# A change to a kernel

A Trainium2 kernel in raw Bass. Each change is traced through the code before it is run; then its result is given, and at the end why.

## The inputs

From the reference program:

~~~python
D_MODEL = 1024
BATCH = 1
SEQ = 512
DEPTH = 1
DEC_BATCH = 8
DEC_SEQ = 4
PAST_LEN = 1024
PAGE_SIZE = 128
D_CONV = D_MODEL // 2
CONV_W = 31
N_HEADS = 16
HEAD_DIM = D_MODEL // N_HEADS
N_KV_HEADS = 4
KV_GROUP = N_HEADS // N_KV_HEADS
IDX_HEADS = 8
IDX_DIM = 64
TOPK_MAX = 256
Q_BLOCK = 128
ROPE_THETA = 500000.0
ROPE_FRAC = 4
PEER_HEADS = 8
PEER_NKEYS = 128
PEER_N_EXPERTS = PEER_NKEYS * PEER_NKEYS
PEER_DQ = 128
PEER_TOPK = 16
PEER_BLOCK = 128
ALPHA = (2.0 * DEPTH) ** 0.25
BETA = (8.0 * DEPTH) ** -0.25
LN_EPS = 1e-5
kernel_name = 'gated_conformer_dsa_peer_decoder_step'
_gather_rows = jax.vmap(lambda a, i: jnp.take(a, i, axis=0))
_drawn_inputs = setup_inputs
def setup_inputs(seed: int = 0) -> dict:
    key = jax.random.key(seed)
    ks = jax.random.split(key, 24)
    n_pages = PAST_LEN // PAGE_SIZE
    n_used = DEC_BATCH * n_pages
    n_pool = n_used + max(1, n_used // 4)
    nrm = lambda k, shape: jax.random.normal(k, shape, dtype=jnp.float32)
    sizes, _ = _proj_layout()
    col_scale = jnp.concatenate([jnp.full((s,), sc, dtype=jnp.float32) for s, sc in
                                 zip(sizes, (1.0, 1.0, 1.0, BETA, 1.0, 1.0, 1.0, 1.0, 1.0))])
    page_table = jax.random.permutation(ks[0], n_pool)[:n_used].reshape(DEC_BATCH, n_pages).astype(jnp.int32)
    return {
        'x_prompt': nrm(ks[1], (BATCH, SEQ, D_MODEL)),
        'x_sample': nrm(ks[2], (DEC_BATCH, DEC_SEQ, D_MODEL)),
        'cache_k': nrm(ks[3], (n_pool, PAGE_SIZE, N_KV_HEADS, HEAD_DIM)),
        'cache_v': nrm(ks[4], (n_pool, PAGE_SIZE, N_KV_HEADS, HEAD_DIM)) * BETA,
        'cache_kidx': nrm(ks[5], (n_pool, PAGE_SIZE, IDX_DIM)),
        'state_conv': nrm(ks[6], (DEC_BATCH, CONV_W - 1, D_CONV)) * 0.5,
        'page_table': page_table,
        'w_in': nrm(ks[7], (D_MODEL, sum(sizes))) * D_MODEL ** -0.5 * col_scale,
        'conv_w': nrm(ks[8], (CONV_W, D_CONV)) * CONV_W ** -0.5,
        'conv_b': nrm(ks[9], (D_CONV,)) * 0.01,
        'conv_ln_g': 1.0 + 0.05 * nrm(ks[10], (D_CONV,)),
        'conv_ln_b': 0.01 * nrm(ks[11], (D_CONV,)),
        'w_conv_out': nrm(ks[12], (D_CONV, D_MODEL)) * D_CONV ** -0.5 * BETA,
        'w_out': nrm(ks[13], (D_MODEL, D_MODEL)) * D_MODEL ** -0.5 * BETA,
        'ln1_g': 1.0 + 0.05 * nrm(ks[14], (D_MODEL,)),
        'ln1_b': 0.01 * nrm(ks[15], (D_MODEL,)),
        'peer_w_query': nrm(ks[16], (D_MODEL, PEER_HEADS, PEER_DQ)) * D_MODEL ** -0.5,
        'peer_keys1': nrm(ks[17], (PEER_HEADS, PEER_NKEYS, PEER_DQ // 2)) * (PEER_DQ // 2) ** -0.5,
        'peer_keys2': nrm(ks[18], (PEER_HEADS, PEER_NKEYS, PEER_DQ // 2)) * (PEER_DQ // 2) ** -0.5,
        'peer_u': nrm(ks[19], (PEER_N_EXPERTS, D_MODEL)) * D_MODEL ** -0.5,
        'peer_v': nrm(ks[20], (PEER_N_EXPERTS, D_MODEL)) * BETA,
        'ln2_g': 1.0 + 0.05 * nrm(ks[21], (D_MODEL,)),
        'ln2_b': 0.01 * nrm(ks[22], (D_MODEL,)),
    }
def setup_inputs(seed=0):
    import zlib
    import numpy as np
    out = dict(_drawn_inputs(seed))
    spreads = {}
    factors = {'conv_b': 4.539, 'conv_ln_b': 6.29, 'ln2_b': 5.67}
    for name, (base, spread) in spreads.items():
        noise = np.random.default_rng([zlib.crc32(name.encode()), seed]).standard_normal(out[name].shape)
        drawn = base * np.exp(spread * noise) if base else spread * noise
        out[name] = __import__('jax').numpy.asarray(drawn.astype(out[name].dtype))
    for name, factor in factors.items():
        out[name] = (out[name] * factor).astype(out[name].dtype)
    return out
~~~

## The kernel

This version passes the check below. Parts that the changes do not touch are left out, as marked.

~~~python
from contextlib import ExitStack
import numpy as np
import concourse.bass as bass
from concourse import mybir
F32 = mybir.dt.float32
U32 = mybir.dt.uint32
I32 = mybir.dt.int32
ALU = mybir.AluOpType
ACT = mybir.ActivationFunctionType
AX = mybir.AxisListType
P = 128
D_MODEL = 1024
SEQ = 512
N_TILES = SEQ // P
DEC_BATCH, DEC_SEQ = 8, 4
N_SAMPLE = DEC_BATCH * DEC_SEQ
N_TOKENS = SEQ + N_SAMPLE
PAST_LEN, PAGE = 1024, 128
N_PAGES = PAST_LEN // PAGE
N_POOL = 80
D_CONV, CONV_W = 512, 31
N_HEADS, HEAD_DIM, N_KV = 16, 64, 4
# ... lines 23 to 25 left out
ROPE_THETA, ROPE_DIM = 500000.0, 16
# ... lines 27 to 29 left out
PEER_HEADS, PEER_NKEYS, PEER_DQ, PEER_TOPK = 8, 128, 128, 16
SLOTS = PEER_HEADS * PEER_TOPK
# ... lines 32 to 35 left out
KC = D_MODEL // P
# ... lines 37 to 49 left out
Z_COLS = Z_GA + D_MODEL
N_ROT = (Z_V - Z_Q) // HEAD_DIM
HEAD_AT = [(2 * (i // 8) + i % 2) * KV_GROUP + i // 2 % KV_GROUP for i in range(N_HEADS)]
BLK = 512
N_BLK = Z_COLS // BLK
BLK_REST = Z_COLS - N_BLK * BLK
RING = 4
CONV_PARAMS = CONV_W + 3
QB = 2 * DEC_SEQ
# ... lines 59 to 61 left out
def _build(nc, io, ctx):
# ... lines 63 to 77 left out
    def sb(name, cols, parts=P, dt=F32):
        return ctx.enter_context(nc.sbuf_tensor(name, [parts, cols], dt))
# ... lines 80 to 86 left out
    zt = sb("zt", Z_COLS)
    small = sb("small", 944)
    z_stage_b = sb("z_stage_b", BLK)
# ... lines 90 to 94 left out
    qT = queries[:, 0:2048]
    qiT = queries[:, 2048:3072]
    soft_score = sb("soft_score", 5 * SEQ)
    soft = soft_score[:, 0:2048]
    score = soft_score[:, 2048:2560]
    bias = sb("bias", SEQ)
# ... lines 101 to 104 left out
    uah = sb("uah", U_COLS + 2 * D_MODEL)
    uT = uah[:, 0:U_COLS]
    actT = uah[:, U_COLS:U_COLS + D_MODEL]
    h_t = uah[:, U_COLS + D_MODEL:]
    eidx = sb("eidx", SLOTS, dt=U32)
    gate = sb("gate", SLOTS)
    late = sb("late", 2 * D_MODEL + RING * P + 6 * SLOTS)
    y_v = late[:, 0:1024]
    h_u = late[:, 1024:2048]
    diag = late[:, 2048:2560]
    gelu_a = late[:, 2560:2688]
    dots = late[:, 2688:2816]
    w_v = late[:, 2816:2944]
    e_v = late[:, 2944:3072].bitcast(U32)
    e_u = late[:, 3072:3200].bitcast(U32)
    g_u = late[:, 3200:3328]
    rings = sb("rings", 2 * RING * D_MODEL)
    rope_tmp = soft[:, 0:2 * N_ROT * ROPE_DIM]
    bank = [ctx.enter_context(nc.psum_tensor(f"bank{i}", [P, BLK], F32)) for i in range(4)]
    acc = ctx.enter_context(nc.psum_tensor("acc", [P, D_MODEL], F32))
    wide = ctx.enter_context(nc.psum_tensor("wide", [P, D_MODEL], F32))
    s_bank = bank[0:2]
    t_bank = bank[2:4]
    zs = nc.dram_tensor("z_rows", (N_TILES + 1, P, Z_COLS), F32, kind="Internal").ap()
    att_s = nc.dram_tensor("att_sample", (DEC_BATCH, P, HEAD_DIM), F32, kind="Internal").ap()
# ... lines 130 to 140 stand in the diff
    pk = peer_keys[:, :].rearrange("p (h n) -> p h n", h=PEER_HEADS)
    cp = conv_p[:, :].rearrange("p (c n) -> p c n", c=CC)
    kT3 = kT[0:HEAD_DIM, :].rearrange("p (h n) -> p h n", h=N_KV)
    v3 = vrows[:, :].rearrange("p (t n) -> p t n", t=N_TILES)
    qT3 = qT[0:HEAD_DIM, :].rearrange("p (h n) -> p h n", h=N_HEADS)
    qiT3 = qiT[0:IDX_DIM, :].rearrange("p (h n) -> p h n", h=IDX_HEADS)
    sc2 = soft[:, 0:2 * SEQ].rearrange("p (b n) -> p b n", b=2)
    pt2 = soft[:, 2 * SEQ:4 * SEQ].rearrange("p (b n) -> p b n", b=2)
# ... lines 149 to 152 left out
    aT3 = actT[:, :].rearrange("p (c n) -> p c n", c=KC)
    u_ring = rings[:, 0:RING * D_MODEL].rearrange("p (r n) -> p r n", r=RING)
    v_ring = rings[:, RING * D_MODEL:].rearrange("p (r n) -> p r n", r=RING)
    dg = diag[:, :].rearrange("p (r n) -> p r n", r=RING)
    sk = zt[:, 0:2048].rearrange("p (h s n) -> p h s n", h=PEER_HEADS, s=2)
    cand = zt[:, 2048:4096].rearrange("p (h n) -> p h n", h=PEER_HEADS)
    onehot = qT[:, :].rearrange("p (x n) -> p x n", n=PEER_TOPK)
# ... lines 160 to 184 left out
    g_max = small[:, 96:104]
    g_sum = small[:, 104:112]
    g_inv = small[:, 112:120]
    logits = small[:, 256:384]
    key_bank = [*t_bank, *s_bank]
# ... lines 190 to 204 stand in the diff
    roped = sem("roped")
    rows_out = sem("rows_out")
    v_kept = sem("v_kept")
    transposed = sem("transposed")
    t_copied = sem("t_copied")
# ... lines 210 to 250 left out
    u_in = [sem(f"u_in{k}") for k in range(RING)]
    v_in = [sem(f"v_in{k}") for k in range(RING)]
# ... lines 253 to 289 left out
    smp_k = zt[:, 0:2 * K_COLS].rearrange("p (j n) -> p j n", j=2)
# ... lines 291 to 293 left out
    smp_e = vrows[0:N_SAMPLE, :].rearrange("p (b n) -> p b n", b=DEC_BATCH)
    smp_p = soft_score[:, 0:K_COLS]
    smp_ki = [soft_score[0:IDX_DIM, K_COLS:2 * K_COLS], zt[0:IDX_DIM, 2 * K_COLS:3 * K_COLS]]
    smp_wb = [soft_score[0:N_SAMPLE, 2056 + 32 * i:2088 + 32 * i] for i in range(2)]
# ... lines 298 to 300 left out
    smp_eb = soft_score[0:N_SAMPLE, 2312:2440]
    smp_o = soft_score[:, 2440:2504]
    smp_score = uah[0:N_SAMPLE, 0:K_COLS]
    smp_relu = uah[0:N_SAMPLE, K_COLS:2 * K_COLS]
# ... lines 305 to 309 left out
    smp_choose = queries[0:N_SAMPLE, 2816:3072]
    smp_sel = smp_choose.rearrange("p (b n) -> p b n", b=DEC_BATCH)
    smp_causal = small[0:N_SAMPLE, 168:168 + DEC_SEQ]
    smp_wi = small[0:N_SAMPLE, 160:168]
    smp_stat = small[:, 176:190]
    smp_acc3 = conv_acc[:, 0:CC * N_SAMPLE].rearrange("p (c b n) -> p c b n", c=CC, b=DEC_BATCH)
    smp_acc = conv_acc[:, 0:CC * N_SAMPLE].rearrange("p (c n) -> p c n", c=CC)
    page_s = small[0:1, 192:192 + DEC_BATCH * N_PAGES].bitcast(I32)
    def wait_apart(eng, semaphore, value):
        eng.wait_ge(semaphore, value)
        eng.sem_inc(passed, 1)
    S_T = N_TILES
    block = ctx.enter_context(nc.Block())
# ... lines 323 to 329 stand in the diff
    AT_S_SUM, AT_S_TOPK, AT_S_ATT, AT_S_TAIL = 0.04, 0.28, 0.66, 1.36
    S_IDX_STEP = (AT_S_TOPK - AT_S_SUM) / DEC_BATCH
    S_ATT_STEP = (AT_S_TAIL - AT_S_ATT) / DEC_BATCH
    def tail_at(x, n):
        return x if n == P else AT_S_TAIL + (x - AT_TAIL) * (2.0 - AT_S_TAIL) / (1.0 - AT_TAIL)
    class Strand:
        def __init__(self, pieces):
            self.pieces = pieces
            self.at = next(pieces, None)
        def step(self):
            self.at = next(self.pieces, None)
    def weave(front, slots, upto=None):
        while slots.at is not None or (front.at is not None and (upto is None or front.at < upto)):
            if slots.at is None or (front.at is not None and front.at < slots.at and (upto is None or front.at < upto)):
                front.step()
            else:
                slots.step()
    def nothing():
        return Strand(iter(()))
    @block.sync
    def _(sp):
# ... lines 351 to 365 stand in the diff
            sp.dma_start(rope[0:n, :], io["rope"][t, 0:n, :]).then_inc(z_loaded, 16)
        def norm_loads(t, n, x_rows):
            sp.wait_ge(hu_ready, t + 1)
            sp.dma_start(h_t[0:n, :], x_rows).then_inc(x_in, 16)
            sp.dma_start(ln_gb[0:n], io["ln1"].partition_broadcast(n)).then_inc(x_in, 16)
        def front(t):
            tile_loads(t, P)
            sp.dma_start(causal[:, :], io["causal"][t]).then_inc(z_loaded, 16)
            sp.wait_ge(u_ready, t + 1)
            sp.dma_start(io["conv_prompt"], zt[P - (CONV_W - 1):P, Z_A:Z_A + D_CONV]).then_inc(rows_out, 16)
            sp.wait_ge(roped, t + 1)
            sp.dma_start(io["k_prompt"][t], zt[:, Z_K:Z_K + D_KV]).then_inc(rows_out, 16)
            sp.dma_start(io["v_prompt"][t], zt[:, Z_V:Z_V + D_KV]).then_inc(rows_out, 16)
            sp.dma_start(io["kidx_prompt"][t], zt[:, Z_KI:Z_KI + IDX_DIM]).then_inc(rows_out, 16)
            sp.wait_ge(pv_mm, t * N_HEADS + N_HEADS)
            norm_loads(t, P, io["x_rows"][t])
# ... lines 382 to 386 left out
        def front_sample():
            n = N_SAMPLE
            yield 0.0
            tile_loads(S_T, n)
# ... lines 391 to 395 left out
            for h in range(IDX_HEADS):
                sp.dma_start(smp_wi[h * DEC_SEQ:(h + 1) * DEC_SEQ, :],
                             zs[S_T, 0:n, Z_WI + h].rearrange("(b q) -> q b", q=DEC_SEQ),
                             allow_slow_non_contiguous=True).then_inc(page_in, 16)
            sp.wait_ge(page_in, 16 * 12)
            sp.wait_ge(u_ready, S_T + 1)
            sp.dma_start(io["conv_sample"][:, CONV_W - 1 - DEC_SEQ:, :],
                         zt[0:n, Z_A:Z_A + D_CONV]).then_inc(rows_out, 16)
            sp.dma_start(io["conv_sample"][:, 0:CONV_W - 1 - DEC_SEQ, :],
                         io["state_conv"][:, DEC_SEQ:, :]).then_inc(rows_out, 16)
            sp.wait_ge(roped, S_T + 1)
            sp.dma_start(io["k_sample"], zt[0:n, Z_K:Z_K + D_KV]).then_inc(rows_out, 16)
            sp.dma_start(io["v_sample"], zt[0:n, Z_V:Z_V + D_KV]).then_inc(rows_out, 16)
            sp.dma_start(io["kidx_sample"], zt[0:n, Z_KI:Z_KI + IDX_DIM]).then_inc(rows_out, 16)
            sp.wait_ge(rows_out, 64 * N_TILES + 80)
            sp.wait_ge(t_copied, N_TILES * GROUPS + 5)
            def page(b, j):
                at = b * N_PAGES + j
                return sp.value_load(page_s[0:1, at:at + 1], min_val=0, max_val=N_POOL - 1)
# ... lines 415 to 421 left out
            for b in range(DEC_BATCH):
# ... lines 423 to 434 left out
                sp.dma_start(smp_v[0:DEC_SEQ, N_PAGES, :],
                             zs[S_T, b * DEC_SEQ:(b + 1) * DEC_SEQ, Z_V:Z_V + D_KV]).then_inc(kv_in, 16)
# ... lines 437 to 441 left out
            sp.dma_start(att_s[DEC_BATCH - 1], smp_o).then_inc(s_rows, 16)
            sp.wait_ge(s_rows, 16 * DEC_BATCH + 16)
            for b in range(DEC_BATCH):
                rows = att_s[b].rearrange("(h q) d -> q h d", q=QB)[0:DEC_SEQ]
                dst = zt[b * DEC_SEQ:(b + 1) * DEC_SEQ, Z_Q:Z_Q + D_MODEL].rearrange("q (h d) -> q h d", h=N_HEADS)
# ... lines 447 to 454 stand in the diff
        sample = Strand(front_sample())
        weave(sample, nothing(), 1.0)
        finish(N_TILES - 2, P, (N_TILES - 1) * SLOTS + RING, io["y_prompt"][N_TILES - 2])
        weave(sample, nothing())
        finish(N_TILES - 1, P, N_TILES * SLOTS + RING, io["y_prompt"][N_TILES - 1])
        n = N_SAMPLE
        sp.wait_ge(routed, S_T + 2)
# ... lines 462 to 467 left out
        for k in range(4):
            rows, cols = slice(n * k, n * (k + 1)), slice(Q_SLOTS * k, Q_SLOTS * (k + 1))
            sp.dma_start(e_u[rows, 0:Q_SLOTS], e_s[:, cols]).then_inc(scratch_in, 16)
            sp.dma_start(g_u[rows, 0:Q_SLOTS], g_s[:, cols]).then_inc(scratch_in, 16)
            sp.dma_start(h_u[rows, :], h_s).then_inc(scratch_in, 16)
        finish(S_T, n, N_TILES * SLOTS + Q_SLOTS + RING, io["y_sample"])
        sp.wait_ge(y_stored, 16 * (N_TILES + 2))
        sp.wait_ge(rows_out, 64 * N_TILES + 80)
    @block.gpsimd
    def _(pool):
        for dst in (uT, kT, kiT, vrows):
            nc.gpsimd.memset(dst, 0.0).then_inc(s_zero, 1)
# ... lines 480 to 485 stand in the diff
        pool.dma_start(iota16, io["iota16"]).then_inc(consts_in, 16)
        pool.dma_start(quarter, io["quarter"]).then_inc(consts_in, 16)
        pool.wait_ge(s_zero, 5)
        def keep_values(t):
            pool.wait_ge(z_loaded, 48 * t + 48)
            nc.gpsimd.tensor_copy(v3[:, t, :], zt[:, Z_V:Z_V + D_KV]).then_inc(v_kept, 1)
        def hand_over(u, v):
            if v is not None:
                pool.wait_ge(dotted, v * SLOTS + SLOTS + RING)
                wait_apart(pool, summed, v * SLOTS + RING)
# ... lines 496 to 504 left out
        def fetch(ring, place, table, numbers, s, done):
            offs = bass.IndirectOffsetOnAxis(ap=numbers[:, s:s + 1], axis=0)
            nc.gpsimd.indirect_dma_start(ring[:, place, :], None, table, offs).then_inc(done[place], 16)
        def fetch_u(u, s):
            wait_apart(pool, dotted, u * SLOTS + s + 1)
            fetch(u_ring, s % RING, io["peer_u"], e_u, s, u_in)
        def fetch_v(v, s):
# ... lines 512 to 514 left out
            fetch(v_ring, s % RING, io["peer_v"], e_v, s, v_in)
        def fetches(u, v, n):
            for s in range(n + LAG):
                if u is not None and s < n:
                    fetch_u(u, s)
# ... lines 520 to 535 stand in the diff
        with pool.Fori(1, N_TILES - 1) as t:
            hand_over(t, t - 1)
            for s in range(N_STEPS):
                if s < SLOTS:
                    fetch_u(t, s)
# ... lines 541 to 545 left out
        for s in range(N_STEPS):
# ... lines 547 to 550 left out
            if s == 2:
                pool.wait_ge(routed, S_T + 1)
# ... lines 553 to 558 left out
        for s in range(Q_SLOTS):
            fetch_u(S_T, s)
        pool.wait_ge(dotted, S_T * SLOTS + Q_SLOTS + RING)
        pool.wait_ge(summed, S_T * SLOTS + RING)
        nc.gpsimd.tensor_copy(e_v, e_u).then_inc(ev_ready, 1)
        pool.wait_ge(ev_ready, S_T + 1)
        for s in range(Q_SLOTS):
            fetch_v(S_T, s)
# ... lines 567 to 601 stand in the diff
            nc.scalar.activation(zt[0:n, Z_GC:], zt[0:n, Z_GC:], ACT.Sigmoid).then_inc(gates_ready, 1)
        def copy_group(g, dst, src):
            act.wait_ge(transposed, g + 1)
            nc.scalar.copy(dst, src).then_inc(t_copied, 1)
        def deviation(number, n):
            act.wait_ge(var_ready, number + 1)
            nc.scalar.activation(rstd[0:n, :], mean_var[0:n, 1:2], ACT.Sqrt).then_inc(std_ready, 1)
        def tail(t, n):
# ... lines 610 to 619 left out
            for r in range(2):
                yield tail_at(0.552 + 0.003 * r, n)
                act.wait_ge(m_trans, 2 * t + r + 1)
                nc.scalar.copy(aT3[:, 4 * r:4 * r + 4, 0:n], quarters(t_bank[r])).then_inc(m_copied, 1)
# ... lines 624 to 626 left out
            for r in range(2):
                yield tail_at(0.642 + 0.003 * r, n)
                act.wait_ge(h_trans, 2 * t + r + 1)
                nc.scalar.copy(aT3[:, 4 * r:4 * r + 4, 0:n], quarters(t_bank[r])).then_inc(h_copied, 1)
            for r in range(2):
                yield tail_at(0.675 + 0.023 * r, n)
                act.wait_ge(pq_mm, 2 * t + r + 1)
                nc.scalar.copy(qhT[:, 4 * r:4 * r + 4, 0:n], quarters(s_bank[r])).then_inc(pq_copied, 1)
# ... lines 635 to 645 left out
        def front(t):
            yield 0.0
            gates(t, P)
            here = bass.ds(t * P, P)
            t_view = [b[:, :].rearrange("p (c n) -> p c n", c=4) for b in t_bank]
            yield 0.025
            copy_group(t * GROUPS, kT3[:, :, here], t_view[0][0:HEAD_DIM])
            copy_group(t * GROUPS + 1, kiT[0:IDX_DIM, here], t_bank[1][0:IDX_DIM, 0:P])
            for g in range(2):
                yield 0.03
                copy_group(t * GROUPS + 2 + g, qiT3[:, 4 * g:4 * g + 4, :], t_view[g % 2][0:IDX_DIM])
            for g in range(4):
                yield 0.035 + 0.002 * g
                copy_group(t * GROUPS + 4 + g, qT3[:, 4 * g:4 * g + 4, :], t_view[g % 2][0:HEAD_DIM])
            chain.link(nc.scalar.copy(uT3[:, :, 0:CONV_W - 1], uT3[:, :, P:P + CONV_W - 1]))
            chain.restart()
            copy_group(t * GROUPS + 8, uT3[:, :, CONV_W - 1:], t_view[0])
            for h in range(IDX_HEADS):
                yield AT_IDX + 0.005 * h + 0.001
                act.wait_ge(idx_mm, t * IDX_HEADS + h + 1)
                if h >= 2:
                    act.wait_ge(idx_used, t * IDX_HEADS + h - 1)
                nc.scalar.activation(sc2[:, h % 2, :], s_bank[h % 2][:, :], ACT.Relu).then_inc(idx_relu, 1)
            def exp(h):
                act.wait_ge(maxed, t * N_HEADS + h + 1)
                nc.scalar.activation(sc2[:, h % 2, :], sc2[:, h % 2, :], ACT.Exp, bias=neg_max[:, h:h + 1],
                                     scale=ATT_SCALE, accum_out=row_sum[:, HEAD_AT[h]:HEAD_AT[h] + 1]).then_inc(exped, 1)
            yield AT_ATT
            exp(0)
            for h in range(N_HEADS):
                if h + 1 < N_HEADS:
                    yield AT_ATT + (h + 1) * HEAD_STEP
                    exp(h + 1)
                yield AT_ATT + (h + 1.05) * HEAD_STEP
                act.wait_ge(p_trans, t * N_HEADS + h + 1)
                if h >= 2:
                    act.wait_ge(pv_mm, t * N_HEADS + h - 1)
                nc.scalar.copy(pt2[:, h % 2, :], t_bank[h % 2][:, :]).then_inc(p_copied, 1)
            yield from tail(t, P)
        def front_sample():
# ... lines 686 to 704 left out
            act.sem_inc(s_idx_mm, 2)
            act.sem_inc(s_idx_sum, 2)
            act.sem_inc(s_pv, 1)
            act.sem_inc(s_idx_relu, 1)
            act.sem_inc(s_o, 1)
            act.sem_inc(s_rows, 16)
            qi_all = smp_qiT.rearrange("p (h n) -> p h n", h=IDX_HEADS)
            for b in range(DEC_BATCH):
# ... lines 713 to 716 left out
                nc.scalar.copy(smp_qi[b % 2], qi_all[:, :, new]).then_inc(s_new, 1)
# ... lines 718 to 724 left out
            for b in range(DEC_BATCH):
                new = slice(b * DEC_SEQ, (b + 1) * DEC_SEQ)
                at = AT_S_ATT + b * S_ATT_STEP
                yield at
                act.wait_ge(s_pv, b + 1)
                for half in range(2):
                    rows = slice(HEAD_DIM * half, HEAD_DIM * (half + 1))
                    nc.scalar.copy(smp_qbd[rows, :, 32 * half:32 * half + 32].rearrange("p j (h q) -> p j h q", q=QB),
                                   smp_qall[rows, :, :, b * DEC_SEQ:b * DEC_SEQ + QB])
                nc.scalar.copy(smp_eb, smp_e[:, b, :])
                nc.scalar.copy(smp_k[:, :, PAST_LEN:], smp_knew[:, :, new]).then_inc(s_qbd, 1)
                yield at + 0.45 * S_ATT_STEP
                act.wait_ge(s_max, b + 1)
                pieces = ((s_bank[0][:, :], 0), (s_bank[1][:, :], BLK), (t_bank[0][:, 0:DEC_SEQ], 2 * BLK))
                for j, (src, col) in enumerate(pieces):
                    last = nc.scalar.activation(smp_p[:, col:col + src.shape[1]], src, ACT.Exp, bias=smp_stat[:, 4:5],
                                                scale=ATT_SCALE, accum_out=smp_stat[:, 5 + j:6 + j])
                last.then_inc(s_exp, 1)
                for j, (src, lo, hi) in enumerate(((t_bank[1], 0, 4), (wide[:, 0:BLK], 4, 8))):
                    yield at + (0.6 + 0.05 * j) * S_ATT_STEP
                    act.wait_ge(s_pt, b * 3 + j + 1)
                    nc.scalar.copy(smp_pt[:, lo:hi, :], src[:, :].rearrange("p (t n) -> p t n", t=4)).then_inc(s_ptc, 1)
                act.wait_ge(s_pt, b * 3 + 3)
                nc.scalar.copy(smp_pt[0:DEC_SEQ, 8, :], wide[0:DEC_SEQ, BLK:BLK + P]).then_inc(s_ptc, 1)
            yield from tail(S_T, n)
        def hand_over(u, v, n=SLOTS, total=None):
            if v is not None:
                act.wait_ge(dotted, v * SLOTS + SLOTS + RING if total is None else total)
                nc.scalar.activation(gelu_a[:, 0:n], dots[:, 0:n], ACT.Gelu).then_inc(gelued, 1)
            if u is not None:
# ... lines 755 to 757 left out
                nc.scalar.copy(h_u, h_t).then_inc(hu_ready, 1)
            if v is not None:
                act.wait_ge(weighted, v + 1)
        def diagonals(v, n, lag, m, weights_id):
            for s in range(n):
                yield (s + lag - 1) / N_STEPS
                act.wait_ge(summed, v * SLOTS + s + 1)
                nc.scalar.activation(dg[:, s % RING, 0:m], weights_id, ACT.Copy,
                                     scale=w_v[:, s:s + 1]).then_inc(diag_ready, 1)
        def finish(v, n):
            act.wait_ge(var2_ready, v + 1)
# ... lines 769 to 777 stand in the diff
            finish(t - 1, P)
        hand_over(N_TILES - 1, N_TILES - 2)
        sample = Strand(front_sample())
        weave(sample, Strand(diagonals(N_TILES - 2, SLOTS, LAG, P, ident[:, :])), 1.0)
        finish(N_TILES - 2, P)
        hand_over(None, N_TILES - 1)
        weave(sample, Strand(1 + x for x in diagonals(N_TILES - 1, SLOTS, 0, P, ident[:, :])))
        finish(N_TILES - 1, P)
        hand_over(None, S_T, Q_SLOTS, S_T * SLOTS + Q_SLOTS + RING)
        weave(nothing(), Strand(diagonals(S_T, Q_SLOTS, 0, N_SAMPLE, quarter)))
        finish(S_T, N_SAMPLE)
# ... lines 789 to 802 stand in the diff
                project(i, r, BLK)
# ... lines 804 to 811 stand in the diff
                if g >= 2:
                    pe.wait_ge(z_copied_b, g - 1)
                for c in range(KC):
                    if c == KC // 2:
                        yield (g + 0.5) / N_GROUPS_B
# ... lines 817 to 822 stand in the diff
            last.then_inc(transposed, 1)
        def product(dst, n, lhs, rhs, chunks, done, lo, hi):
            for half in range(2):
                for c in range(chunks):
                    yield lo + (hi - lo) * (half * chunks + c) / (2 * chunks)
                    last = nc.tensor.matmul(dst[0:n, half * BLK:(half + 1) * BLK], lhs[:, c, 0:n],
                                            rhs[:, c, half * BLK:(half + 1) * BLK], start=(c == 0),
                                            stop=(c == chunks - 1))
# ... lines 831 to 837 left out
        def tail(t, n):
# ... lines 839 to 856 left out
            halves(zt[:, Z_GC:Z_GC + D_MODEL], n, m_trans)
            yield tail_at(0.558, n)
            pe.wait_ge(m_copied, 2 * t + 2)
            yield from product(wide, n, aT3, wou, KC, out_mm, tail_at(0.56, n), tail_at(0.618, n))
# ... lines 861 to 865 left out
            for r in range(2):
                for h in range(4):
                    yield tail_at(0.65 + 0.006 * (4 * r + h), n)
                    for c in range(KC):
                        col = (4 * r + h) * PEER_DQ
# ... lines 871 to 875 left out
            for j in range(4):
                rows = slice(64 * (j % 2), 64 * (j % 2) + 64)
# ... lines 878 to 882 left out
        def front(t):
# ... lines 884 to 938 left out
        def front_sample():
# ... lines 940 to 942 left out
            pe.wait_ge(roped, S_T + 1)
# ... lines 944 to 977 left out
            for b in range(DEC_BATCH):
                at = AT_S_ATT + b * S_ATT_STEP
# ... lines 980 to 983 left out
                for i, (dst, _, col, width) in enumerate(spans):
# ... lines 985 to 988 left out
                    for j in range(2):
                        last = nc.tensor.matmul(dst[64 * j:64 * j + 64, 0:width], smp_qbd[:, j, :],
                                                smp_k[:, j, col:col + width], start=False, stop=(j == 1),
                                                skip_group_check=True)
                last.then_inc(s_qk, 1)
                yield at + 0.5 * S_ATT_STEP
                pe.wait_ge(s_exp, b + 1)
                for dst, lo in ((t_bank[1], 0), (wide, 4)):
                    for j in range(4):
                        last = nc.tensor.transpose(dst[:, j * P:(j + 1) * P], smp_p[:, (lo + j) * P:(lo + j + 1) * P],
                                                   ident[:, :])
                    last.then_inc(s_pt, 1)
                nc.tensor.transpose(wide[0:DEC_SEQ, BLK:BLK + P], smp_p[:, PAST_LEN:], ident[:, :]).then_inc(s_pt, 1)
                yield at + 0.7 * S_ATT_STEP
# ... lines 1003 to 1005 left out
                for j in range(N_PAGES + 1):
                    rows = P if j < N_PAGES else DEC_SEQ
                    last = nc.tensor.matmul(wide[:, BLK:BLK + D_KV], smp_pt[0:rows, j, :], smp_v[0:rows, j, :],
                                            start=(j == 0), stop=(j == N_PAGES))
                last.then_inc(s_pv, 1)
            yield from tail(S_T, n)
        def experts(v, n, lag, m):
            for s in range(n):
                yield (s + lag) / N_STEPS
                if s == 0:
                    pe.wait_ge(acc_taken, v + 1)
                    for half in range(2):
                        nc.tensor.matmul(acc[0:m, half * BLK:(half + 1) * BLK], zero[:, 0:m], wou[:, half, 0:BLK],
                                         start=True, stop=False, skip_group_check=True)
                pe.wait_ge(v_in[s % RING], v * (16 * SLOTS // RING) + s // RING * 16 + 16)
                pe.wait_ge(diag_ready, v * SLOTS + s + 1)
                for half in range(2):
                    last = nc.tensor.matmul(acc[0:m, half * BLK:(half + 1) * BLK], dg[:, s % RING, 0:m],
                                            v_ring[:, s % RING, half * BLK:(half + 1) * BLK], start=False,
                                            stop=False, skip_group_check=True)
                last.then_inc(summed, 1)
        pe.sem_inc(summed, RING)
# ... lines 1028 to 1034 stand in the diff
        weave(sample, Strand(experts(N_TILES - 2, SLOTS, LAG, P)), 1.0)
        weave(sample, Strand(1 + x for x in experts(N_TILES - 1, SLOTS, 0, P)))
        weave(nothing(), Strand(experts(S_T, Q_SLOTS, 0, N_SAMPLE)))
    @block.vector
    def _(dve):
        chain = Chain(dve, dve_chain)
        V = nc.vector
        def rotate(t, n):
            dve.wait_ge(z_loaded, 48 * t + 48)
            dve.wait_ge(sig_b, t + 1)
            V.tensor_tensor(zt[0:n, Z_A:Z_A + D_CONV], zt[0:n, Z_A:Z_A + D_CONV], zt[0:n, Z_B:Z_B + D_CONV],
                            ALU.mult).then_inc(u_ready, 1)
            x = zt[0:n, Z_Q:Z_V].rearrange("p (h d) -> p h d", d=HEAD_DIM)[:, :, 0:ROPE_DIM]
            half = ROPE_DIM // 2
# ... lines 1049 to 1051 left out
            sin = [rope[0:n, ROPE_DIM + half * k:ROPE_DIM + half * (k + 1)].unsqueeze(1).to_broadcast([n, N_ROT, half])
                   for k in range(2)]
            V.tensor_tensor(with_cos, x, cos, ALU.mult)
            V.tensor_tensor(with_sin[:, :, 0:half], x[:, :, half:], sin[0], ALU.mult)
            chain.link(V.tensor_tensor(with_sin[:, :, half:], x[:, :, 0:half], sin[1], ALU.mult))
            V.tensor_tensor(x, with_cos, with_sin, ALU.add).then_inc(roped, 1)
        def take_top(values, rounds, lo, hi):
            top = top8[0:values.shape[0], :]
            for k in range(rounds):
                yield lo + (hi - lo) * k / rounds
                chain.link(V.max(top, values))
                if k % 2 == 0 and values.shape[1] > BLK:
                    yield lo + (hi - lo) * (k + 0.5) / rounds
                chain.link(V.match_replace(values, top, values, TAKEN))
        def norm(dst, src, n, width, number, second=False):
            st, mv, rs = (f_stats, f_mean_var, f_rstd) if second else (stats, mean_var, rstd)
            k = width // BLK
            for i in range(k):
                m = chain.mark(V.bn_stats(st[0:n, 6 * i:6 * i + 6], src[0:n, i * BLK:(i + 1) * BLK]))
# ... lines 1071 to 1077 left out
        def tail(t, n):
# ... lines 1079 to 1115 left out
            for hd in range(PEER_HEADS):
                yield tail_at(0.84 + 0.01 * hd, n)
                s, lo = cand[0:n, hd, :], PEER_TOPK * hd
# ... lines 1119 to 1156 left out
        def front(t):
# ... lines 1158 to 1207 left out
        def front_sample():
# ... lines 1209 to 1243 left out
            for b in range(DEC_BATCH):
# ... lines 1245 to 1257 left out
                for g in range(N_KV):
                    rows = slice(32 * g, 32 * g + 32)
# ... lines 1260 to 1266 left out
        def keep_h(v, m):
            V.tensor_scalar(y_v[0:m, :], h_u[0:m, :], ALPHA, None, ALU.mult).then_inc(hu_read, 1)
        def weigh(v, n):
# ... lines 1270 to 1272 left out
            dve.wait_ge(summed, v * SLOTS + RING)
            V.tensor_tensor(w_v[:, 0:n], gelu_a[:, 0:n], g_u[:, 0:n], ALU.mult).then_inc(weighted, 1)
        def products(u, n):
            for s in range(n):
# ... lines 1277 to 1279 left out
                dve.wait_ge(u_in[s % RING], u * (16 * SLOTS // RING) + s // RING * 16 + 16)
# ... lines 1281 to 1283 left out
        def finish(v, n, total):
# ... lines 1285 to 1287 left out
            V.tensor_tensor(y, y_v[0:n, :], acc[0:n, :], ALU.add).then_inc(acc_taken, 1)
# ... lines 1289 to 1294 left out
        dve.sem_inc(dotted, RING)
        dve.sem_inc(acc_taken, 1)
        dve.sem_inc(routed, 1)
# ... lines 1298 to 1302 left out
        with dve.Fori(1, N_TILES - 1) as t:
            keep_h(t - 1, P)
            weigh(t - 1, SLOTS)
            weave(Strand(front(t + 1)), Strand(products(t, SLOTS)))
            finish(t - 1, P, t * SLOTS + RING)
        keep_h(N_TILES - 2, P)
        weigh(N_TILES - 2, SLOTS)
        sample = Strand(front_sample())
        weave(sample, Strand(products(N_TILES - 1, SLOTS)), 1.0)
        finish(N_TILES - 2, P, (N_TILES - 1) * SLOTS + RING)
        keep_h(N_TILES - 1, P)
        weigh(N_TILES - 1, SLOTS)
        weave(sample, nothing())
        finish(N_TILES - 1, P, N_TILES * SLOTS + RING)
        dve.wait_ge(scratch_in, 16 * 20)
        weave(nothing(), Strand(products(S_T, Q_SLOTS)))
        keep_h(S_T, N_SAMPLE)
        weigh(S_T, Q_SLOTS)
        finish(S_T, N_SAMPLE, S_T * SLOTS + Q_SLOTS + RING)
def _rope_tables():
    half = ROPE_DIM // 2
    inv = np.power(np.float32(ROPE_THETA), -np.arange(half, dtype=np.float32) / np.float32(half)).astype(np.float32)
    pos = np.zeros((N_TILES + 1, P), np.float32)
    pos[:N_TILES] = np.arange(SEQ).reshape(N_TILES, P)
    pos[N_TILES, :N_SAMPLE] = PAST_LEN + np.arange(N_SAMPLE) % DEC_SEQ
    angle = (pos[:, :, None] * inv).astype(np.float32)
    cos, sin = np.cos(angle), np.sin(angle)
    return np.concatenate([cos, cos, -sin, sin], -1).astype(np.float32)
def kernel(**inputs):
    import concourse.bacc as bacc
    from concourse.bass_utils import run_bass_kernel_spmd
    a = {k: np.asarray(v) for k, v in inputs.items()}
    f = np.float32
    def chunks(w):
        c = w.shape[0] // P
        return np.ascontiguousarray(w.reshape(c, P, -1).transpose(1, 0, 2).reshape(P, -1))
# ... lines 1339 to 1345 stand in the diff
    qi0 = v0 + D_KV
    ki0 = qi0 + IDX_HEADS * IDX_DIM
    wi0 = ki0 + IDX_DIM
    w = a["w_in"]
    q_cols = [w[:, q0 + h * HEAD_DIM:q0 + (h + 1) * HEAD_DIM] for h in HEAD_AT]
    w = np.concatenate([w[:, :q0], *q_cols, w[:, k0:v0], w[:, qi0:wi0], w[:, v0:qi0], w[:, wi0:]], 1)
    wb = w[:, :N_BLK * BLK].reshape(KC, P, N_BLK, BLK).transpose(2, 1, 0, 3)
    conv_params = np.concatenate([a["conv_w"], a["conv_b"][None], a["conv_ln_g"][None], a["conv_ln_b"][None]], 0).T
    keys = np.concatenate([a["peer_keys1"].transpose(2, 0, 1), a["peer_keys2"].transpose(2, 0, 1)], 0)
    state = np.zeros((DEC_BATCH, CONV_W - 1 + DEC_SEQ, D_CONV), f)
    state[:, :CONV_W - 1] = a["state_conv"]
    query, key = np.arange(SEQ).reshape(N_TILES, P, 1), np.arange(SEQ)
    causal = np.where(key <= query, f(0), f(MASKED)).astype(f)
    n = np.arange(N_SAMPLE)
    causal_sample = np.where(np.arange(DEC_SEQ)[None] <= (n % DEC_SEQ)[:, None], f(0), f(MASKED)).astype(f)
# ... lines 1361 to 1369 stand in the diff
        "w_conv_out": chunks(a["w_conv_out"]),
        "w_out": chunks(a["w_out"]),
        "w_query": chunks(a["peer_w_query"].reshape(D_MODEL, -1)),
        "peer_keys": np.ascontiguousarray(keys.reshape(P, -1)),
        "conv_params": chunks(np.ascontiguousarray(conv_params)),
        "ln1": np.stack([a["ln1_g"], a["ln1_b"]]),
        "ln2": np.stack([a["ln2_g"], a["ln2_b"]]),
# ... lines 1377 to 1379 left out
        "spread": np.ascontiguousarray(spread.reshape(N_SAMPLE, -1)),
        "choose": np.ascontiguousarray(choose.reshape(N_SAMPLE, -1)),
        "ident": np.eye(P, dtype=f),
        "iota16": np.tile(np.arange(PEER_TOPK, dtype=f), (P, 1)),
        "quarter": np.tile(np.eye(N_SAMPLE, dtype=f), (4, 1)),
        "page_table": a["page_table"].reshape(1, -1),
        "state_T": chunks(np.ascontiguousarray(state.transpose(2, 0, 1).reshape(D_CONV, -1))),
        "state_conv": a["state_conv"],
        "cache_kT": np.ascontiguousarray(
            a["cache_k"].reshape(N_POOL, PAGE, 2, P).transpose(0, 3, 2, 1).reshape(N_POOL, P, -1)),
        "cache_v": a["cache_v"].reshape(N_POOL, PAGE, D_KV),
        "kidx_T": np.ascontiguousarray(a["cache_kidx"].transpose(0, 2, 1)),
# ... lines 1392 to 1394 left out
    outputs = {
        "y_prompt": (N_TILES, P, D_MODEL),
        "y_sample": (N_SAMPLE, D_MODEL),
# ... lines 1398 to 1401 left out
        "k_sample": (N_SAMPLE, D_KV),
        "v_sample": (N_SAMPLE, D_KV),
        "kidx_sample": (N_SAMPLE, IDX_DIM),
# ... lines 1405 to 1407 left out
    io = {}
    for name, array in arrays.items():
        io[name] = nc.dram_tensor(name, array.shape, mybir.dt.from_np(array.dtype), kind="ExternalInput").ap()
    for name, shape in outputs.items():
        io[name] = nc.dram_tensor(name, shape, F32, kind="ExternalOutput").ap()
# ... lines 1413 to 1426 left out
~~~

## The check

Each version is built for the chip and then run in the instruction-level simulator with its race detector on. The run must end, and the outputs must be finite and agree with the reference within bounds. A version can fail by a data race, a semaphore race, a deadlock, NaN or inf, wrong values, a read of memory that it has not written, or a refusal by the build. The simulator fills memory that was never written with NaN and refuses most reads of bytes that still belong to an earlier tile. The race detector takes semaphore waits and drains, with what follows from them, as order. Queue order serves between TensorE's matmuls and transposes, except in the row-tile case below; on another engine it does not order a compute instruction's write after an earlier compute instruction's read, whatever the distance. It also counts as data races, when nothing orders them, two engines on one PSUM bank and 32-partition quadrant, reads included; two matmuls from different row tiles of one tiling mode into one bank and quadrant; and two Pool instructions in which different Q7 cores both read or both write the same 16 partitions, the cores being counted from each operand's start partition. A wait on an engine's compute instruction covers its earlier compute instructions. Most reads of SBUF or PSUM bytes last written under another tensor's name are refused, padding included.

## Change 1, to the kernel above

~~~diff
--- before.py
+++ after.py
@@ -130,11 +130,13 @@
     e_s = nc.dram_tensor("e_sample", (N_SAMPLE, SLOTS), U32, kind="Internal").ap()
     g_s = nc.dram_tensor("g_sample", (N_SAMPLE, SLOTS), F32, kind="Internal").ap()
     h_s = nc.dram_tensor("h_sample", (N_SAMPLE, D_MODEL), F32, kind="Internal").ap()
-    N_A = P + N_SAMPLE
-    xT_a = zt[:, 0:KC * N_A].rearrange("p (c n) -> p c n", c=KC)
-    xT_b = late[:, 0:KC * (SEQ - P)].rearrange("p (c n) -> p c n", c=KC)
+    xT_a = zt[:, 0:KC * P].rearrange("p (c n) -> p c n", c=KC)
+    xT_b = late[:, 0:2 * KC * P].rearrange("p (c n) -> p c n", c=KC)
+    xT_c = [y_v.rearrange("p (c n) -> p c n", c=KC),
+            diag[:, 0:KC * N_SAMPLE].rearrange("p (c n) -> p c n", c=KC)]
+    w_halves = rings[:, RING * D_MODEL:].rearrange("p (r c n) -> p r c n", r=2, c=KC // 2)
     w_ring = rings[:, :].rearrange("p (r c n) -> p r c n", r=2, c=KC)
-    z_stage = qT.rearrange("p (s n) -> p s n", s=4)
+    z_stage = qT[:, 0:2 * BLK].rearrange("p (s n) -> p s n", s=2)
     wco = w_conv_out[:, :].rearrange("p (c n) -> p c n", c=CC)
     wou = w_out[:, :].rearrange("p (c n) -> p c n", c=KC)
     wqu = w_query[:, :].rearrange("p (c n) -> p c n", c=KC)
@@ -190,15 +192,22 @@
     def sem(name):
         return ctx.enter_context(nc.semaphore(name))
     xT_in = sem("xT_in")
+    xT_b_in = sem("xT_b_in")
+    xT_c_in = sem("xT_c_in")
     w_in = [sem("w_in0"), sem("w_in1")]
     w_in_b = [sem("w_in_b0"), sem("w_in_b1")]
+    w_in_c = [sem("w_in_c0"), sem("w_in_c1")]
     consts_in = sem("consts_in")
     projected = sem("projected")
     z_copied = sem("z_copied")
-    z_stored = [sem(f"z_stored{k}") for k in range(4)]
+    z_stored = [sem(f"z_stored{k}") for k in range(2)]
     projected_b = sem("projected_b")
     z_copied_b = sem("z_copied_b")
     z_stored_b = sem("z_stored_b")
+    projected_c = sem("projected_c")
+    z_copied_c = sem("z_copied_c")
+    z_stored_c = sem("z_stored_c")
+    half_used = sem("half_used")
     z_loaded = sem("z_loaded")
     sig_b = sem("sig_b")
     u_ready = sem("u_ready")
@@ -323,7 +332,8 @@
     GROUPS = 9
     LAG = 6
     N_STEPS = SLOTS + LAG
-    N_GROUPS_B = 3 * (N_BLK + 1)
+    N_GROUPS_B = 2 * (N_BLK + 1)
+    HALF_EVERY = SLOTS // (2 * N_BLK + 2)
     Q_SLOTS = SLOTS // 4
     AT_IDX, AT_TOPK, AT_ATT, AT_TAIL, AT_PEER = 0.05, 0.09, 0.20, 0.48, 0.71
     HEAD_STEP = (AT_TAIL - AT_ATT) / N_HEADS
@@ -351,15 +361,15 @@
         sp.dma_start(xT_a, io["xT_a"]).then_inc(xT_in, 16)
         for r in range(2):
             sp.dma_start(w_ring[:, r], io["w_in"][r]).then_inc(w_in[r], 16)
-        sp.dma_start(xT_b, io["xT_b"]).then_inc(xT_in, 16)
         with sp.Fori(1, N_BLK // 2) as i:
             for r in range(2):
-                sp.wait_ge(projected, (i * 2 + (r - 1)) * 2)
+                sp.wait_ge(projected, i * 2 + (r - 1))
                 sp.dma_start(w_ring[:, r], io["w_in"][i * 2 + r]).then_inc(w_in[r], 16)
-        sp.wait_ge(projected, (N_BLK - 1) * 2)
+        sp.wait_ge(projected, N_BLK - 1)
         sp.dma_start(w_ring[:, 0, :, 0:BLK_REST], io["w_in_rest"]).then_inc(w_in[0], 16)
-        for k in range(4):
-            sp.wait_ge(z_stored[k], 16 * (N_BLK // 2 + 1) + 16 * (k < 2))
+        sp.dma_start(xT_b, io["xT_b"]).then_inc(xT_b_in, 16)
+        for k in range(2):
+            sp.wait_ge(z_stored[k], 16 * (N_BLK // 2 + 1) + 16 * (k < 1))
         def tile_loads(t, n):
             sp.wait_ge(routed, t + 1)
             sp.dma_start(zt[0:n, :], zs[t, 0:n, :]).then_inc(z_loaded, 16)
@@ -447,8 +457,12 @@
                 sp.dma_start(dst, rows).then_inc(scratch_in, 16)
             norm_loads(S_T, n, io["x_rows"][S_T, 0:n, :])
         front(0)
+        sp.wait_ge(projected_b, N_GROUPS_B)
+        for j in range(2):
+            sp.dma_start(xT_c[j], io[f"xT_c{j}"]).then_inc(xT_c_in, 16)
         sp.wait_ge(z_stored_b, 16 * N_GROUPS_B)
         front(1)
+        sp.wait_ge(z_stored_c, 16 * N_GROUPS_B)
         with sp.Fori(1, N_TILES - 1) as t:
             front(t + 1)
             finish(t - 1, P, t * SLOTS + RING, io["y_prompt"][t - 1])
@@ -480,6 +494,7 @@
         nc.gpsimd.memset(zero, 0.0).then_inc(s_zero, 1)
         for s_ in (eu_ready, gu_ready):
             pool.sem_inc(s_, 1)
+        pool.wait_ge(w_in[1], 16)
         for dst, src in ((ident, "ident"), (conv_p, "conv_params"), (w_conv_out, "w_conv_out"), (w_out, "w_out"),
                          (w_query, "w_query"), (peer_keys, "peer_keys")):
             pool.dma_start(dst[:, :], io[src]).then_inc(consts_in, 16)
@@ -520,16 +535,32 @@
                 if v is not None and s >= LAG:
                     fetch_v(v, s - LAG)
         keep_values(0)
-        pool.wait_ge(projected, 2 * (N_BLK + 1))
+        pool.wait_ge(projected, N_BLK + 1)
         for i in range(N_BLK + 1):
             if i >= 2:
-                pool.wait_ge(projected_b, 3 * (i - 1))
+                pool.wait_ge(projected_b, 2 * (i - 1))
             dst, src = (w_ring[:, i % 2], io["w_in"][i]) if i < N_BLK else (w_ring[:, i % 2, :, 0:BLK_REST],
                                                                             io["w_in_rest"])
             pool.dma_start(dst, src).then_inc(w_in_b[i % 2], 16)
         pool.wait_ge(projected_b, N_GROUPS_B)
+        def fetch_half(k):
+            i, half = k // 2, k % 2
+            if i >= 1:
+                if half == 0:
+                    pool.wait_ge(half_used, i)
+                else:
+                    pool.wait_ge(projected_c, 2 * i)
+            rows = slice(KC // 2 * half, KC // 2 * (half + 1))
+            if i < N_BLK:
+                pool.dma_start(w_halves[:, half], io["w_in"][i][:, rows, :]).then_inc(w_in_c[half], 16)
+            else:
+                pool.dma_start(w_halves[:, half, :, 0:BLK_REST], io["w_in_rest"][:, rows, :]).then_inc(w_in_c[half], 16)
+        fetch_half(0)
+        fetch_half(1)
         hand_over(0, None)
         for s in range(SLOTS):
+            if s % HALF_EVERY == HALF_EVERY - 1 and s // HALF_EVERY < 2 * N_BLK:
+                fetch_half(s // HALF_EVERY + 2)
             fetch_u(0, s)
             if s == 6:
                 keep_values(1)
@@ -567,35 +598,34 @@
     @block.scalar
     def _(act):
         chain = Chain(act, act_chain)
-        act.sem_inc(z_copied, 4)
-        for k in range(4):
+        act.sem_inc(z_copied, 2)
+        for k in range(2):
             act.sem_inc(z_stored[k], 16)
         act.sem_inc(y_stored, 16)
         act.sem_inc(hu_ready, 1)
         def store_block(i, r, width):
-            for j, (t, n) in enumerate(((0, P), (S_T, N_SAMPLE))):
-                k = 2 * r + j
-                act.wait_ge(projected, i * 4 + k + 1)
-                act.wait_ge(z_stored[k], i * 16 + 16)
-                nc.scalar.copy(z_stage[0:n, k, 0:width], bank[k][0:n, 0:width]).then_inc(z_copied, 1)
-                act.wait_ge(z_copied, i * 4 + k + 5)
-                act.dma_start(zs[t, 0:n, bass.ds(i * (2 * BLK) + r * BLK, width)],
-                              z_stage[0:n, k, 0:width]).then_inc(z_stored[k], 16)
+            act.wait_ge(projected, i * 2 + (r + 1))
+            act.wait_ge(z_stored[r], i * 16 + 16)
+            nc.scalar.copy(z_stage[:, r, 0:width], bank[r][:, 0:width]).then_inc(z_copied, 1)
+            act.wait_ge(z_copied, i * 2 + (r + 3))
+            act.dma_start(zs[0, :, bass.ds(i * (2 * BLK) + r * BLK, width)],
+                          z_stage[:, r, 0:width]).then_inc(z_stored[r], 16)
         with act.Fori(0, N_BLK // 2) as i:
             store_block(i, 0, BLK)
             store_block(i, 1, BLK)
         store_block(N_BLK // 2, 0, BLK_REST)
-        def store_blocks_b():
+        def store_blocks(first, ready, copied, stored):
             for g in range(N_GROUPS_B):
-                yield (g + 0.8) / N_GROUPS_B
-                i, t = g // 3, 1 + g % 3
+                yield (g + 1.4) / N_GROUPS_B
+                i, t = g // 2, first + g % 2
+                n = P if t < S_T else N_SAMPLE
                 width = BLK if i < N_BLK else BLK_REST
-                act.wait_ge(projected_b, g + 1)
+                act.wait_ge(ready, g + 1)
                 if g:
-                    act.wait_ge(z_stored_b, 16 * g)
-                nc.scalar.copy(z_stage_b[:, 0:width], acc[:, g % 2 * BLK:g % 2 * BLK + width]).then_inc(z_copied_b, 1)
-                act.wait_ge(z_copied_b, g + 1)
-                act.dma_start(zs[t, :, i * BLK:i * BLK + width], z_stage_b[:, 0:width]).then_inc(z_stored_b, 16)
+                    act.wait_ge(stored, 16 * g)
+                nc.scalar.copy(z_stage_b[0:n, 0:width], acc[0:n, g % 2 * BLK:g % 2 * BLK + width]).then_inc(copied, 1)
+                act.wait_ge(copied, g + 1)
+                act.dma_start(zs[t, 0:n, i * BLK:i * BLK + width], z_stage_b[0:n, 0:width]).then_inc(stored, 16)
         def gates(t, n):
             act.wait_ge(z_loaded, 48 * t + 48)
             nc.scalar.activation(zt[0:n, Z_B:Z_B + D_CONV], zt[0:n, Z_B:Z_B + D_CONV], ACT.Sigmoid).then_inc(sig_b, 1)
@@ -769,9 +799,9 @@
             nc.scalar.activation(f_rstd[0:n, :], f_mean_var[0:n, 1:2], ACT.Sqrt).then_inc(std2_ready, 1)
         act.wait_ge(consts_in, 128)
         act.wait_ge(s_zero, 5)
-        weave(Strand(front(0)), Strand(store_blocks_b()))
+        weave(Strand(front(0)), Strand(store_blocks(1, projected_b, z_copied_b, z_stored_b)))
         hand_over(0, None)
-        weave(Strand(front(1)), nothing())
+        weave(Strand(front(1)), Strand(store_blocks(3, projected_c, z_copied_c, z_stored_c)))
         with act.Fori(1, N_TILES - 1) as t:
             hand_over(t, t - 1)
             weave(Strand(front(t + 1)), Strand(diagonals(t - 1, SLOTS, LAG, P, ident[:, :])))
@@ -789,14 +819,12 @@
     @block.tensor
     def _(pe):
         def project(i, r, width):
-            for j, (col, n) in enumerate(((0, P), (P, N_SAMPLE))):
-                k = 2 * r + j
-                pe.wait_ge(z_copied, i * 4 + k + 1)
-                for c in range(KC):
-                    last = nc.tensor.matmul(bank[k][0:n, 0:width], xT_a[:, c, col:col + n],
-                                            w_ring[:, r, c, 0:width], start=(c == 0), stop=(c == KC - 1))
-                last.then_inc(projected, 1)
-        pe.wait_ge(xT_in, 32)
+            pe.wait_ge(z_copied, i * 2 + (r + 1))
+            for c in range(KC):
+                last = nc.tensor.matmul(bank[r][:, 0:width], xT_a[:, c, :], w_ring[:, r, c, 0:width], start=(c == 0),
+                                        stop=(c == KC - 1))
+            last.then_inc(projected, 1)
+        pe.wait_ge(xT_in, 16)
         with pe.Fori(0, N_BLK // 2) as i:
             for r in range(2):
                 pe.wait_ge(w_in[r], i * 16 + 16)
@@ -804,8 +832,9 @@
         pe.wait_ge(w_in[0], 16 * (N_BLK // 2) + 16)
         project(N_BLK // 2, 0, BLK_REST)
         def project_b():
+            pe.wait_ge(xT_b_in, 16)
             for g in range(N_GROUPS_B):
-                i, t = g // 3, g % 3
+                i, t = g // 2, g % 2
                 width = BLK if i < N_BLK else BLK_REST
                 yield g / N_GROUPS_B
                 pe.wait_ge(w_in_b[i % 2], 16 * (i // 2) + 16)
@@ -817,6 +846,27 @@
                     last = nc.tensor.matmul(acc[:, g % 2 * BLK:g % 2 * BLK + width], xT_b[:, c, t * P:(t + 1) * P],
                                             w_ring[:, i % 2, c, 0:width], start=(c == 0), stop=(c == KC - 1))
                 last.then_inc(projected_b, 1)
+        def project_c():
+            for k in range(2 * (N_BLK + 1)):
+                i, half = k // 2, k % 2
+                width = BLK if i < N_BLK else BLK_REST
+                yield k / N_GROUPS_B
+                if k == 0:
+                    pe.wait_ge(xT_c_in, 32)
+                pe.wait_ge(w_in_c[half], 16 * i + 16)
+                for j, n in enumerate((P, N_SAMPLE)):
+                    if j:
+                        yield (k + 0.5) / N_GROUPS_B
+                    if half == 0 and i:
+                        pe.wait_ge(z_copied_c, 2 * (i - 1) + j + 1)
+                    for c in range(KC // 2):
+                        last = nc.tensor.matmul(acc[0:n, j * BLK:j * BLK + width], xT_c[j][:, KC // 2 * half + c, :],
+                                                w_halves[:, half, c, 0:width], start=(half == 0 and c == 0),
+                                                stop=(half == 1 and c == KC // 2 - 1))
+                    if half == 1:
+                        last.then_inc(projected_c, 1)
+                if half == 0:
+                    last.then_inc(half_used, 1)
         def transpose_group(dst, parts, n, width):
             for i, part in enumerate(parts):
                 last = nc.tensor.transpose(dst[0:width, i * n:(i + 1) * n], part, ident[0:n, 0:n])
@@ -1028,7 +1078,7 @@
         pe.wait_ge(consts_in, 128)
         pe.wait_ge(s_zero, 5)
         weave(Strand(front(0)), Strand(project_b()))
-        weave(Strand(front(1)), nothing())
+        weave(Strand(front(1)), Strand(project_c()))
         with pe.Fori(1, N_TILES - 1) as t:
             weave(Strand(front(t + 1)), Strand(experts(t - 1, SLOTS, LAG, P)))
         sample = Strand(front_sample())
@@ -1339,7 +1389,7 @@
     x = np.zeros((N_TILES + 1, P, D_MODEL), f)
     x[:N_TILES] = a["x_prompt"].reshape(N_TILES, P, D_MODEL)
     x[N_TILES, :N_SAMPLE] = a["x_sample"].reshape(N_SAMPLE, D_MODEL)
-    tokens = x.reshape(-1, D_MODEL)[:N_TOKENS]
+    tokens = x.reshape(-1, D_MODEL)
     q0 = 2 * D_CONV
     k0 = q0 + N_HEADS * HEAD_DIM
     v0 = k0 + D_KV
@@ -1361,9 +1411,13 @@
     batch, row_q = np.arange(DEC_BATCH), np.arange(P) % QB % DEC_SEQ
     spread = (n[:, None, None] == batch[None, :, None] * DEC_SEQ + row_q[None, None, :]).astype(f)
     choose = (n[None, None, :] == batch[None, :, None] * DEC_SEQ + (n % DEC_SEQ)[:, None, None]).astype(f)
+    def tokens_T(lo, hi):
+        return chunks(np.ascontiguousarray(tokens[lo:hi].T)).reshape(P, KC, -1)
     arrays = {
-        "xT_a": chunks(np.ascontiguousarray(np.concatenate([tokens[:P], tokens[SEQ:]]).T)).reshape(P, KC, -1),
-        "xT_b": chunks(np.ascontiguousarray(tokens[P:SEQ].T)).reshape(P, KC, -1),
+        "xT_a": tokens_T(0, P),
+        "xT_b": tokens_T(P, 3 * P),
+        "xT_c0": tokens_T(3 * P, SEQ),
+        "xT_c1": tokens_T(SEQ, SEQ + N_SAMPLE),
         "x_rows": x,
         "w_in": np.ascontiguousarray(wb),
         "w_in_rest": np.ascontiguousarray(w[:, N_BLK * BLK:].reshape(KC, P, -1).transpose(1, 0, 2)),
~~~

### Trace

1. Hunks in order.
 - `xT_a` becomes one tile of 1024 columns in `zt`. `xT_b` becomes `late[:, 0:2048]`. `xT_c` lies in `y_v` and `diag[:, 0:256]`. `w_halves` is the upper half of `rings`. `z_stage` has two slots.
 - Semaphores: `xT_b_in`, `xT_c_in`, `w_in_c`, the `_c` family and `half_used` are new; `z_stored` shrinks to 2.
 - `N_GROUPS_B` becomes 2 * 11 = 22 and `HALF_EVERY` 128 // 22 = 5.
 - sync: new counts, the `xT_b` load moves, and `xT_c` loads and a `z_stored_c` wait appear.
 - gpsimd: constants wait for `w_in[1]`, and `fetch_half` is mixed into the `fetch_u(0, s)` loop.
 - scalar: one stage slot per block, and `store_blocks` is used twice.
 - tensor: `project` has one group, and `project_c` is woven with `front(1)`.
 - host: four token arrays.

2. Sizes. `Z_COLS` is 1024 + 1024 + 256 + 256 + 512 + 64 + 8 + 1024 + 1024 = 5192, so `N_BLK` is 10 and `BLK_REST` 72. `w_halves` is 2 * 4 * 512 = 4096 columns, exactly the upper half of `rings`. `xT_c1` is 8 * 32 = 256 columns of `diag`. Shapes agree with `tokens_T`.

3. First pass. Block m on PE waits `z_copied` m + 1 with 2 given at the start: block 2 waits for 3, the copy of block 0. On sync, block 2 waits `projected` 1 and the rest block waits 9, which is block 8 done. `z_stored[0]` ends at 16 + 6 * 16 = 112 and `z_stored[1]` at 96, the values waited for. All counts close.

4. Could `z_stage_b` be overwritten at `g == 0` of the second `store_blocks`, which waits for no store? It runs at 1.4 / 22 = 0.064, after `gates(1)`. That needs `z_loaded` 96, which sync issues only after `z_stored_b` 352. Closed.

5. Could `fetch_v(0, 0)` overwrite `w_halves` early? Before it comes `fetch_u(1, 6)`, which waits `dotted` 135, three products of tile 1. Those products need the `h_u` that ACT copies in its next `hand_over`, after all 22 stores of `project_c`. This closes if the products wait for that copy, on a line left out.

6. Does PE write `acc` for k = 0 while ACT still copies group 20 or 21 of `project_b`? Group 21 waits only `z_copied_b` 20. The `if half == 0 and i` guard skips i = 0, and `xT_c_in` and `w_in_c` follow only `projected_b`. Equal positions let the slot go first in `weave`. Only a wait ahead of the first yield of PE's `front(1)` would order this; that line is left out. The suspicion stays open as a possible race.

7. Does `keep_h(0)` write `y_v` while PE reads `xT_c[0]` at k = 20 and 21? Pool's last half fetch proves only `projected_c` 20. A late ACT piece that DVE waits for could prove more, but lines 635 to 645 are left out. Also open.

8. Can the new waits inside Pool's `fetch_u(0, s)` loop form a cycle? At s = 5m + 4, Pool runs `fetch_half(m + 2)` before `fetch_u(0, s)`, and this needs `project_c` piece m finished (`half_used` or `projected_c`). Until then only fetches 0 to 5m + 3 exist.
 - m = 0: s = 4 waits for piece 0, position 0 and 0.023. PE needs little of `front(1)`. It passes.
 - m = 14: s = 74 calls `fetch_half(16)`, i = 8, half 0, waiting `half_used` 8. That increment follows the second matmul group of k = 14, at 14.5 / 22 = 0.659.
 - m = 19: s = 99 calls `fetch_half(21)`, waiting `projected_c` 20.

9. What must PE have done before 0.659? `weave` issues every front piece with a smaller position first. Those include the output product (0.56 to 0.618), the transposes of h (ACT copies them at 0.642), and the first query heads at 0.65. The h transposes need `norm` on DVE, which needs the output product, so its pieces lie between about 0.618 and 0.642.

10. What does DVE do before that norm? Its Fori weaves `front(t + 1)` with `products(t, SLOTS)`, and Pool's overlap of `fetch_u(0, s)` with tile 1 implies the same pairing for tile 1; that line and the yield in `products` are left out. With positions like `experts`, over `N_STEPS` = 134, a piece at 0.62 follows products up to about 0.62 * 134 = 83. Even with a lag of 6 it is about 77. Product 74 waits for `u_in` of slot 74.

11. The cycle then closes. Pool holds `fetch_u(0, 74)` until k = 14 is finished. PE holds k = 14 behind h's transposes. DVE holds h's norm behind product 74, which waits for Pool's fetch. Only 0 to 73 were issued, and the ring gives no extra data. Each engine takes its stream in order, so timing cannot free it.

12. The cadence explains the direction: Pool asks for piece m at (5m + 4) / 134, about 0.037m, while PE reaches it at 0.045m. The gap grows with m. Near m = 6 (s = 34, PE to 0.295) the attention heads may already close the loop, because PE's transposes need ACT's exponentials, which wait `maxed` from DVE near 0.26, about product 35. Whether it stops there or at m = 14 does not change the finding.

13. Weighing. Counts, shapes and staging hold. The Pool, PE and DVE cycle stands on every schedule, given the weave positions that the code uses elsewhere. The `acc` handover at k = 0 and `y_v` at `keep_h(0)` are possible races whose deciding lines are not printed; the first would be met earlier if real. The forecast is a hang in the first `fetch_u` loop, with a data race as second choice.

Verdict before the run: it deadlocks (chance of passing: 7 in 100).

### Result

The version failed with a data race.

~~~text
PsumBankConflict: PSUM bank conflict (core 0): Activation READ(acc) and the earlier PE WRITE(acc) both use PSUM bank 4, partitions 0-31, and nothing orders them: the earlier instruction is PE instruction #579 and engine Activation is only synchronized with PE instructions through #569.
Prior Instruction I-9920 :  PE Matmult out=[dt.float32@acc_set:[[1024, 128], [1, 512]]] in=[dt.float32@rings_set+4608:[[8192, 128], [1, 512]], dt.float32@late_set+128:[[3328, 128], [1, 128]]] start_tensor_calc=False stop_tensor_calc=False tile_size=(128, 128) tile_position=(0, 0) 
Current Instruction I-7318 : ACT TensorCopy wait:S[z_stored_b]>=320 out=[dt.float32@z_stage_b_set:[[512, 128], [1, 72]]] in=[dt.float32@acc_set:[[1024, 128], [1, 72]]]  update:S[z_copied_b]++1
~~~

## Trying a fix

Step 6 found it: PE #579 is `k == 0` writing `acc`; ACT's 72-column read after `z_stored_b` 320 is group 20. PE needs `z_copied_b` 22 first. Handovers after `project_c` get waits too (`acc`; `y_v`, step 7). `HALF_EVERY` 6 removes the likely cycle of step 11.

~~~diff
--- before.py
+++ after.py
@@ -334,5 +334,5 @@
     N_STEPS = SLOTS + LAG
     N_GROUPS_B = 2 * (N_BLK + 1)
-    HALF_EVERY = SLOTS // (2 * N_BLK + 2)
+    HALF_EVERY = SLOTS // (2 * N_BLK)
     Q_SLOTS = SLOTS // 4
     AT_IDX, AT_TOPK, AT_ATT, AT_TAIL, AT_PEER = 0.05, 0.09, 0.20, 0.48, 0.71
@@ -854,4 +854,5 @@
                 if k == 0:
                     pe.wait_ge(xT_c_in, 32)
+                    pe.wait_ge(z_copied_b, N_GROUPS_B)
                 pe.wait_ge(w_in_c[half], 16 * i + 16)
                 for j, n in enumerate((P, N_SAMPLE)):
@@ -1080,4 +1081,5 @@
         weave(Strand(front(0)), Strand(project_b()))
         weave(Strand(front(1)), Strand(project_c()))
+        pe.wait_ge(z_copied_c, N_GROUPS_B)
         with pe.Fori(1, N_TILES - 1) as t:
             weave(Strand(front(t + 1)), Strand(experts(t - 1, SLOTS, LAG, P)))
@@ -1351,4 +1353,5 @@
         weave(Strand(front(1)), Strand(products(0, SLOTS)))
         chain.restart()
+        dve.wait_ge(projected_c, N_GROUPS_B)
         with dve.Fori(1, N_TILES - 1) as t:
             keep_h(t - 1, P)
~~~

All 22 copies out of `acc` now precede `project_c`, and its reads and copies precede `keep_h(0)` and the experts. No wait needs later work of its own engine. At interval 6, Pool waits for piece m after fetches 0 to 6m + 4; PE's position (m + 0.5) / 22 likely needs products only to there, and slot 119 issues the last half. That margin is thin and rests on left-out yields, so a deadlock is the main risk. Chance of passing: 77 in 100.

The patched version passed the check.

The run confirms that the four hunks together pass (not run on a chip). It proves none alone: the hang of step 11 and both extra handovers stay untested, and the likely cycle rests on left-out yields. The wait at `k == 0` cures the reported fault. The sentence about `keep_h(0)` before the run was too wide: DVE's wait for `projected_c` puts PE's reads of `xT_c[0]` before `keep_h(0)`, but not ACT's last copies out of `acc`, which do not touch `y_v`; those copies come before the experts through PE's wait. `pe.wait_ge(z_copied_c, N_GROUPS_B)` may repeat order that the load of tile 2 gives. PE loses overlap with the last copies, and the halves are requested less often.

## Why change 1 failed

The deciding rule, two engines on one bank and quadrant with nothing ordering them, is the check's, and the Trainium skill's PSUM page states it for the chip. An overlap there raises `PSUM_COLLISION` and spoils reads, and an early write destroys group 20, so on a chip the output can be wrong.

Before the change, `front(1)` was woven with `nothing()`. The next printed PE write of `acc` stood in `experts`, behind `front(1)`, whose tile is loaded after `sp.wait_ge(z_stored_b, 16 * N_GROUPS_B)`.

The trace in hindsight. Step 6 reached the exact pair, then left it open on an imagined wait ahead of the first yield. The printed code already pointed to the race: both waits of k = 0 rest on `projected_b`, the `i` guard drops `z_copied_c`, and `weave` runs the slot on equal positions.

Step 13 went wrong: "stands on every schedule, given the weave positions that the code uses elsewhere". Steps 9 and 10 had assumed the yield positions of DVE's `norm` and `products` without seeing them, and step 11 built on both, so certainty was unearned. Step 13 also conceded that the `acc` fault would be met earlier. It falls at k = 0, long before `fetch_u(0, 74)`, so it should have been ranked first.

The hang stays unproved. The patched version's run ended, but that version also raises `HALF_EVERY` from 5 to 6, so its run does not settle whether the failing version would hang. Nor does it settle step 7's suspicion about `y_v`, because the patched version has DVE wait for `projected_c` before `keep_h(0)`.

To carry over. When a new producer loop reuses a PSUM tensor right after an old one, check that its first trip, which skips the steady-state wait, is ordered after the consumer's last copies, by a wait of its own or through other waits, and not merely after the old producer's own count.
